# A change to a kernel

A Trainium2 kernel in Tile. Each change is traced through the code before it is run; then its result is given, and at the end why.

## The inputs

From the reference program:

~~~python
D_MODEL = 2048
BATCH = 1
SEQ = 256
DEPTH = 2
DEC_BATCH = 8
DEC_SEQ = 4
PAST_LEN = 2048
PAGE_SIZE = 128
N_META = 16
CONV_K = 4
CHUNK = 64
MIX_W = D_MODEL
GROUP_W = MIX_W // 4
N_HEADS_GRP = 4
HEAD_V = GROUP_W // N_HEADS_GRP
DN_DK = HEAD_V
GLA_DK = HEAD_V // 2
RET_DK = HEAD_V // 2
GLA_RANK = 16
GLA_TAU = 16
LRU_BLOCKS = N_HEADS_GRP
LRU_C = 8
ROPE_BASE = 10000.0
EPS = 1e-6
DN_QKV_W = 3 * N_HEADS_GRP * DN_DK
IN_SIZES = (DN_QKV_W, N_HEADS_GRP, N_HEADS_GRP, GROUP_W,
            N_HEADS_GRP * GLA_DK, N_HEADS_GRP * GLA_DK, GROUP_W, GLA_RANK,
            N_HEADS_GRP * RET_DK, N_HEADS_GRP * RET_DK, GROUP_W, MIX_W)
IN_W = sum(IN_SIZES)
kernel_name = 'hymba_delta_lru_gla_retention_step'
~~~

The reference program's inputs, by name, type and shape:

~~~text
x_prompt: float32 [1, 256, 2048]
x_sample: float32 [8, 4, 2048]
state_delta: float32 [2, 8, 4, 128, 128]
state_delta_conv: float32 [2, 8, 3, 1536]
state_lru: float32 [2, 8, 512]
state_lru_conv: float32 [2, 8, 3, 512]
state_gla: float32 [2, 8, 4, 64, 128]
state_ret: float32 [2, 8, 4, 64, 128]
meta_tokens: float32 [16, 2048]
norm_w: float32 [2, 2048]
w_in: float32 [2, 2048, 6168]
conv_a: float32 [2, 4, 1536]
a_log: float32 [2, 4]
dt_bias: float32 [2, 4]
norm_a: float32 [2, 128]
conv_b: float32 [2, 4, 512]
conv_b_bias: float32 [2, 512]
lru_wa: float32 [2, 4, 128, 128]
lru_ba: float32 [2, 512]
lru_wx: float32 [2, 4, 128, 128]
lru_bx: float32 [2, 512]
lru_lambda: float32 [2, 512]
gla_w2: float32 [2, 16, 256]
gla_b2: float32 [2, 256]
norm_c: float32 [2, 128]
w_out: float32 [2, 2048, 2048]
final_norm: float32 [2048]
~~~

## The kernel

This version passes the check below. Parts that the changes do not touch are left out, as marked.

~~~python
import math
from contextlib import ExitStack
import numpy as np
import concourse.bass as bass
import concourse.tile as tile
from concourse import mybir
from concourse._compat import with_exitstack
F32 = mybir.dt.float32
F32R = mybir.dt.float32r
U8 = mybir.dt.uint8
AF = mybir.ActivationFunctionType
ALU = mybir.AluOpType
PSUM = bass.MemoryType.PSUM
DRAM = bass.MemoryType.DRAM
L = 2
T = 304
TP = 272
KT = 16
NM = 16
NIN = 49
CH = [(0, 128), (128, 128), (256, 48)]
LEVELS = [64, 32, 16, 8, 4, 2, 1]
LN = {64: 256, 32: 256, 16: 256, 8: 272, 4: 272, 2: 304, 1: 304}
MLEV = [16, 8, 4, 2, 1]
def tile_order():
    o = [("small", 0)]
    def mat(m):
        for p in range(2):
            o.extend([(m + "q", p), (m + "k", p), (m + "v", 2 * p), (m + "v", 2 * p + 1)])
# ... lines 30 to 38 left out
KU = 4
HB = 4
RB = 4
NH = KT // KU
NW = 18
NN = 18
NS9 = 5
KEEP = 6
LATE = 19
RETIRE = 32
BACKLOG = 2
QUEUE = 2.5
MARGIN = 0.25
SLACK = 0.4
SLICED = ("levm", "cst", "par", "bufs", "cvo", "o", "xs")
BIG = ("xh", "xl", "xf")
FT = 4
SPARE = 6
GATES = [4, 5, 6, 7, 0, 1, 8, 9, 10, 11, 12, 13, 14, 15, 2, 3]
ORDER = tile_order()
def columns(kind, i):
    if kind == "conv":
        return (128 * i if i < 12 else 1544 + 128 * (i - 12)), 128
    base = {"gq": 2056, "gk": 2312, "gv": 2568, "rq": 3096, "rk": 3352, "rv": 3608, "gate": 4120}[kind]
    return base + 128 * i, 128
PC = {}
# ... lines 65 to 71 left out
NPAR = _n + 16
CC = {}
# ... lines 74 to 78 left out
NCST = _n
def seq_of(c, j):
    if c < 2:
        return 0, j
    return (0, j) if j < 16 else (1 + (j - 16) // 4, (j - 16) % 4)
def slot(u, j):
    if j < 16:
        return 32 * (j // 4) + 16 * u + 8 + j % 4
    b, t = (j - 16) // 4, (j - 16) % 4
    return 32 * (b % 4) + 16 * u + 4 * (b // 4) + t
def constants():
    f = np.float32
    c = np.zeros((128, NCST), f)
    def put(name, a):
        c[:, CC[name]:CC[name] + a.shape[1]] = a
    put("id", np.eye(128, dtype=f))
    mask = np.full((128, T), -1e30, f)
    diag = np.zeros((128, T), f)
    lev = np.zeros((128, len(MLEV), T), f)
    lg = np.log(f(1.0) - f(2.0) ** (f(-5.0) - np.arange(4, dtype=f))).astype(f)
    D = np.zeros((128, 4, T), f)
    FS = np.zeros((128, 2, T), f)
    TS = np.zeros((128, 3, 4), f)
# ... lines 102 to 139 left out
        for dst, src, n in ((0, 0, 4), (32, 4, 4), (64, 8, 16)):
# ... lines 141 to 144 left out
    pos = np.concatenate([np.arange(TP), np.tile(2048 + np.arange(4), 8)]).astype(f)
# ... lines 146 to 149 left out
    ret = np.stack([np.concatenate([rot, FS[:, p], D[:, 2 * p], D[:, 2 * p + 1]], 1) for p in range(2)])
# ... lines 151 to 160 left out
class Clocks:
    def __init__(self):
        self.t = dict.fromkeys("PAVGSD", 0.0)
        self.wrote, self.read, self.slot = {}, {}, {}
        self.ready = 0.0
        self.last = ""
    @property
    def pe(self):
        return self.t["P"]
    def key(self, ap):
        n = ap.tensor.name
        n = self.slot.get(n, n)
        if n.split("_")[0] in BIG:
            return n, ap.offset % (KT * T) // T
        return (n, ap.offset) if n.split("_")[0] in SLICED else n
    def seen(self, table, k, kind="-"):
        end, by = table.get(k, (0.0, kind))
        return end if by == kind else end + 0.1
    def free(self, ap):
        k = self.key(ap)
        return max(self.seen(self.wrote, k), self.seen(self.read, k))
    def settled(self, ap):
        return self.seen(self.wrote, self.key(ap)) + SLACK <= self.pe
    def op(self, kind, cost, outs, ins):
# ... lines 185 to 204 left out
        self.ready = max(self.ready, end + MARGIN)
def size(ap):
    n = 1
    for s in ap.shape[1:]:
        n *= s
    return n
def price(kind, name, n, ap, cols):
    if kind == "P":
        rate = 0.0009 if name == "transpose" else 0.00167 if cols is None else 0.000425
# ... lines 214 to 227 left out
class Engine:
    def __init__(self, real, kind, clocks):
        self.real, self.kind, self.clocks = real, kind, clocks
    def __getattr__(self, name):
        f = getattr(self.real, name)
        def call(*a, **k):
            r = f(*a, **k)
            aps = [x for x in a if hasattr(x, "tensor")]
            out = k["out"] if "out" in k else aps.pop(0)
            ins = aps + [v for q, v in k.items() if q != "out" and hasattr(v, "tensor")]
            cols = None if self.kind == "P" else sum(size(x) == 1 for x in ins)
            if self.kind == "P" and ins[0].dtype == F32R:
                cols = 1
            self.clocks.op(self.kind, price(self.kind, name, size(out), out, cols), [out], ins)
            return r
        return call
class Threads:
    def __init__(self, clocks):
        self.live, self.clocks = [], clocks
    def add(self, g, first=False):
        t = [g, self.clocks.ready]
        self.live.insert(0, t) if first else self.live.append(t)
    def poll(self, slack=BACKLOG):
        c = self.clocks
        for t in list(self.live):
            if t[1] > c.pe or max(c.t["A"], c.t["V"]) > c.pe + slack or c.t["S"] > c.pe + QUEUE:
                continue
            c.ready = 0.0
            try:
                next(t[0])
                t[1] = c.ready
            except StopIteration:
                self.live.remove(t)
    def idle(self):
        self.clocks.t["P"] += 0.2
        self.poll()
@with_exitstack
def trunk(ctx: ExitStack, tc: tile.TileContext, I, O):
    nc = tc.nc
    clk = Clocks()
    pe, act, dve, pool, sp = (Engine(e, k, clk) for e, k in ((nc.tensor, "P"), (nc.scalar, "A"), (nc.vector, "V"),
                                                             (nc.gpsimd, "G"), (nc.sync, "S")))
    mul, add, sub = ALU.mult, ALU.add, ALU.subtract
    table = [None]
    SETS = {AF.Exp: ("natural_log_exp_and_others",), AF.Ln: ("natural_log_exp_and_others",),
            AF.Silu: ("silu_and_others",), AF.Sigmoid: ("sigmoid_and_others",),
            AF.Tanh: ("sigmoid_and_others", "silu_and_others")}
    def tables(func):
        want = SETS.get(func)
        if want and table[0] not in want:
            nc.scalar.preload_act_table_set(want[0])
            clk.t["A"] += 1.3
            table[0] = want[0]
    def activ(out, in_, func, **kw):
        tables(func)
        act.activation(out, in_, func, **kw)
    def fetch(out, in_):
        sp.dma_start(out=out, in_=in_)
    def store(out, in_):
        r = clk.ready
        sp.dma_start(out=out, in_=in_)
        clk.ready = r
    def settled(*bs):
        while not all(clk.settled(b) for b in bs):
            yield
    one = ctx.enter_context(tc.tile_pool(name="one", bufs=1))
    wp = ctx.enter_context(tc.tile_pool(name="wp", bufs=3))
    two = ctx.enter_context(tc.tile_pool(name="two", bufs=2))
    pm = ctx.enter_context(tc.tile_pool(name="pm", bufs=2, space=PSUM))
    pb = ctx.enter_context(tc.tile_pool(name="pb", bufs=3, space=PSUM))
    dr = ctx.enter_context(tc.tile_pool(name="dr", bufs=1, space=DRAM))
    ctx.enter_context(tc.manual_schedule())
    cst = one.tile([128, NCST], F32, name="cst")
    par = one.tile([128, NPAR], F32, name="par")
    levm = one.tile([128, len(MLEV), T], U8, name="levm")
    ones = one.tile([128, 128], F32, name="ones")
    eps = one.tile([128, 4], F32, name="eps")
    def C(name, a=0, n=1):
        return cst[:, CC[name] + a:CC[name] + a + n]
    def PA(name, l, a=0, n=1):
        k = PC[name, l] if (name, l) in PC else PC[name]
        return par[:, k + a:k + a + n]
    ident = C("id", 0, 128)
    xh = one.tile([128, KT, T], F32R, name="xh", tag="xh")
    xl = one.tile([128, KT, T], F32R, name="xl")
    rstd = one.tile([128, T], F32, name="rstd")
    ssq = one.tile([128, T], F32, name="ssq")
    bufs = one.tile([128, 16, 24], F32, name="bufs")
    cvo = one.tile([128, 16, 27], F32, name="cvo")
    lst = one.tile([128, L, 4, 8], F32, name="lst")
    lso = one.tile([128, 4, 9], F32, name="lso")
    w2 = one.tile([128, L, 256], F32, name="w2")
    col = one.tile([128, 4, 3, 4], F32, name="col")
    rowt = one.tile([128, T], F32, name="rowt")
    coef = one.tile([128, 1], F32, name="coef")
    nlam = one.tile([128, 8], F32, name="nlam")
    glP = [one.tile([128, T], F32, name=f"glP{p}") for p in range(2)]
    zpad = [one.tile([128, 384], F32, name=f"z{i}") for i in range(2)]
    lx = {k: one.tile([128, 384], F32, name=f"lx{k}") for k in "de"}
    ktb = one.tile([112, 128], F32, name="ktb")
    vtb = one.tile([112, 128], F32, name="vtb")
    els = one.tile([128, 12], F32, name="els")
    tsb = one.tile([128, 4], F32, name="tsb")
    o_dram = dr.tile([128, KT, T], F32, name="o_dram")
    xs_dram = dr.tile([128, KT, T], F32, name="xs_dram")
    scr_rows = [dr.tile([8, T], F32, name=f"rows{l}") for l in range(L)]
    def place(i, dtype):
        return one.tile([128, T], dtype, name=f"m{i}", tag=f"m{i}")
# ... lines 336 to 338 left out
    wides = [[0.0, one.tile([128, 384], F32, name=f"g{i}")] for i in range(NW)]
    narrows = [[0.0, one.tile([128, T], F32, name=f"n{i}")] for i in range(NN)]
    spare, lent = [], {}
    S9s = [[0.0, one.tile([128, 9, 128], F32, name=f"s9_{i}")] for i in range(NS9)]
    at = {"e": 0}
    def lend(old):
        spare.clear()
        lent.clear()
        for i in range(2 * KT):
            b = place(i, F32)
            lent[id(b)] = i // 2
            spare.append([max([clk.pe] + [clk.free(t) for t in old]), b])
    def ripe(q):
        return [x for x in q if x[0] <= clk.pe]
    def choose(wide):
        w = ripe(wides)
        if wide:
            return wides, w
        m = [x for x in ripe(spare) if lent[id(x[1])] >= at["e"] - RETIRE]
        n = ripe(narrows)
        if m and (at["e"] < LATE or not n):
            return spare, sorted(m, key=lambda x: -lent[id(x[1])])
        return (narrows, n) if n else (wides, w if len(w) > KEEP else [])
    def take(n=1, wide=False):
        r = []
        while len(r) < n:
            q, c = choose(wide)
            if c:
                q.remove(c[0])
                r.append(c[0][1])
            else:
                yield
        return r if n > 1 else r[0]
    def take_now(wide=False):
        for _ in range(600):
            q, c = choose(wide)
            if c:
                q.remove(c[0])
                return c[0][1]
            bg.idle()
        raise RuntimeError("no buffer")
    def give(*bs):
        for b in bs:
            q = spare if id(b) in lent else wides if b.shape[1] == 384 else narrows
            q.append([clk.free(b), b])
    def claim(kt):
        i = GATES.index(kt)
        bs = [x for x in ripe(spare) if lent[id(x[1])] == i]
        if len(bs) < 2:
            return False
        for x in bs:
            spare.remove(x)
        mh[kt], ml[kt] = place(2 * i, F32R), place(2 * i + 1, F32R)
        return True
    def take9():
        while not ripe(S9s):
            yield
        x = min(ripe(S9s), key=lambda x: x[0])
        S9s.remove(x)
        return x[1]
    def give9(*bs):
        S9s.extend([clk.free(b), b] for b in bs)
    turn = {}
    def spin(t, tag, n):
        turn[tag] = (turn.get(tag, -1) + 1) % n
        clk.slot[t.tensor.name] = f"{tag}{turn[tag]}"
        return t
    def pt(tag):
        return spin(pb.tile([128, 512], F32, tag=tag, name=tag), tag, 3)
    def pmain():
        return spin(pm.tile([128, 512], F32, tag="main", name="main"), "main", 2)
    units = []
    for l in range(L):
        for ph, n in (("in", NIN), ("out", KT)):
            units += [(l, ph, e, q) for e in range(n) for q in range(NH) if ph == "out" or e or q == 0]
    units[:FT * NH + 1] = [(0, "in", e, q) for q in range(NH) for e in range(1, FT + 1)] + units[:1]
    raws, his, los = {}, {}, {}
    def load(u):
        if u >= len(units):
            return
        l, ph, e, q = units[u]
        raws[u] = spin(wp.tile([128, KU, 128], F32, tag="raw", name="raw", bufs=RB), "raw", RB)
        if ph == "in" and e == 0:
            store(raws[u], I["w_small"][l])
        else:
            store(raws[u], (I["w_in"][l, e - 1] if ph == "in" else I["w_out"][l, e])[:, KU * q:KU * q + KU, :])
    def split(u):
        if u >= len(units):
            return
        r = raws.pop(u)
        if units[u][1] == "in" and units[u][2] == 0:
            his[u] = los[u] = r
            return
        his[u] = spin(wp.tile([128, KU, 128], F32R, tag="hi", name="hi", bufs=HB), "hi", HB)
        los[u] = spin(wp.tile([128, KU, 128], F32R, tag="lo", name="lo", bufs=HB), "lo", HB)
        activ(his[u], r, AF.Copy)
        dve.tensor_sub(los[u], r, his[u].bitcast(F32))
    bg = Threads(clk)
    got = {}
    def need(*keys):
        while not all(k in got and (not hasattr(got[k], "tensor") or clk.settled(got[k])) for k in keys):
            yield
    def x_piece(l, kt, x):
        x_split(l, kt, x)
        squares(kt, x)
    def x_split(l, kt, x):
        nw = PA("nw", l, kt)
        activ(xh[:, kt, :], x, AF.Copy, scale=nw)
        dve.scalar_tensor_tensor(xl[:, kt, :], x, nw, xh[:, kt, :].bitcast(F32), op0=mul, op1=sub)
    def squares(kt, x, sq=None, last=False):
        a = ssq[:, T - x.shape[-1]:]
        if kt == 0:
            activ(a, x, AF.Square)
        else:
            if sq is None:
                sq = spin(two.tile([128, T], F32, tag="sq", name="sq"), "sq", 2)
            sq = sq[:, T - x.shape[-1]:]
            activ(sq, x, AF.Square)
            if last:
                return sq
            pool.tensor_add(a, a, sq)
    def finish_rstd(c0=0, more=None):
        ps = pt("e")
        r = rstd[:, c0:]
        pe.matmul(ps[:, c0:T], ones, ssq[:, c0:], start=True, stop=more is None)
        if more is not None:
            pe.matmul(ps[:, c0:T], ones, more, start=False, stop=True)
        activ(r, ps[:, c0:T], AF.Ln, scale=1.0 / 2048, bias=eps[:, 0:1])
        activ(r, r, AF.Exp, scale=-0.5)
    def seqs(t):
        return t[:, 275:331].rearrange("p (b s) -> p b s", s=7)
    def fours(t):
        return t[:, TP:T].rearrange("p (b s) -> p b s", s=4)
    def evac_conv(l, i, ps):
        ct = spin(two.tile([128, 332], F32, tag="ct", name="ct", bufs=3), "ct", 3)
        out = take_now()
        sv = seqs(ct)
        pool.memset(ct[:, 0:3], 0.0)
        pool.tensor_copy(out=sv[:, :, 0:3], in_=bufs[:, i, :].rearrange("p (b s) -> p b s", s=3))
        dve.tensor_mul(ct[:, 3:275], ps[:, 0:TP], rstd[:, 0:TP])
        dve.tensor_mul(sv[:, :, 3:7], fours(ps), fours(rstd))
        pool.tensor_copy(out=cvo[:, i, 0:3], in_=ct[:, 272:275])
        pool.tensor_copy(out=cvo[:, i, 3:27].rearrange("p (b s) -> p b s", s=3), in_=sv[:, :, 4:7])
        bg.add(conv_taps(l, i, ct, out), first=True)
    def conv_taps(l, i, ct, out):
        yield
        sv = seqs(ct)
        acc = spin(two.tile([128, 332], F32, tag="acc", name="acc"), "acc", 2)
# ... lines 487 to 499 left out
    def evac_plain(key, ps, scale=None, c0=0):
        t = take_now(key[0] in ("gk", "rk"))
        if scale is None:
            dve.tensor_mul(t[:, c0:T], ps[:, c0:T], rstd[:, c0:])
        else:
            dve.scalar_tensor_tensor(t[:, :T], ps[:, :T], scale, rstd, op0=mul, op1=mul)
        got[key] = t
    def rows_thread(l):
# ... lines 508 to 516 left out
        R = slice(0, 64)
# ... lines 518 to 529 left out
        dve.tensor_scalar(a[R, :T], a[R, :T], coef[R, 0:1], None, op0=mul)
        dve.tensor_tensor_scan(rowt[0:4, :], C("rm", 0, T)[0:4], a[0:4, :T], 0.0, op0=mul, op1=add)
        yield
        v = fours(rowt[0:4])
        dve.tensor_sub(b[0:4, 0:32].rearrange("p (b s) -> p b s", s=4),
                       v[:, :, 3:4].to_broadcast([4, 8, 4]), v)
        activ(rowt[32:36, :], a[32:36, :T], AF.Copy)
        for c0, n in ((0, 128), (128, 128), (256, 16)):
            activ(rowt[64:68, c0:c0 + n], rowt[0:4, c0:c0 + n], AF.Identity, scale=-1.0,
                  bias=rowt[0:4, c0 + n - 1:c0 + n])
        yield
        activ(rowt[64:68, TP:T], b[0:4, 0:32], AF.Copy)
        yield
        store(scr_rows[l][0:4, :], rowt[0:4, :])
        store(scr_rows[l][4:8, :], rowt[32:36, :])
        yield
        ps = pt("e")
        for c, (c0, n) in enumerate(CH):
            pe.transpose(ps[:n, 128 * c:128 * c + 96], rowt[0:96, c0:c0 + n], ident[0:96, 0:96])
        for c, (c0, n) in enumerate(CH):
            q = lambda k: ps[:n, 128 * c + 32 * k:128 * c + 32 * k + 4]
# ... lines 551 to 577 left out
    def stash(l, kt, o):
        if at["e"] > RETIRE and len(ripe(narrows)) >= SPARE:
            got["o", l, kt] = o
        else:
            store(o_dram[:, kt, :], o[:, :T])
            give(o)
            got["o", l, kt] = None
    def spots(x, u, rows, src):
        x = x[rows].rearrange("p (j g w) -> p j g w", j=3, g=4)
        src = src[rows, 256:304].rearrange("p (j g t) -> p j g t", j=3, g=4)
        for j, c in ((0, 8), (1, 0), (2, 4)):
            pool.tensor_copy(out=x[:, j, :, 16 * u + c:16 * u + c + 4], in_=src[:, j])
    def reads(tag, x, S9):
        ps = pt(tag)
        for j in (1, 2, 0):
            for g in range(4):
                pe.matmul(ps[32 * g:32 * g + 32, 0:128], x[:, 128 * j + 32 * g:128 * j + 32 * g + 32],
                          S9[:, 4 * j - 3 + g if j else 0, :], start=j == 1, stop=j == 0)
        return ps[:, 0:128]
    def state_update(tag, lhsT, vm, S9):
        k = lhsT.shape[0]
        for p0, n in ((0, 4), (4, 4), (8, 1)):
            ps = pt(tag)
            pe.matmul(ps[:, :128 * n], lhsT, vm[:k, p0:p0 + n, :], start=True, stop=True)
            dve.tensor_add(S9[:, p0:p0 + n, :], S9[:, p0:p0 + n, :],
                           ps[:, :128 * n].rearrange("p (b v) -> p b v", v=128))
            yield
    def spread(vm, v, rows):
        pool.tensor_mul(vm[:rows], v[:rows, None, :].to_broadcast([rows, 9, 128]),
                        C("m9", 0, 9)[:rows, :, None].to_broadcast([rows, 9, 128]))
    def o_norm(tag, l, kt, ot, sq, wcol, scale, bias, lnscale):
        ps = pt(tag)
        pe.matmul(ps[:, :T], ones, sq[:, :T], start=True, stop=True)
        activ(sq[:, :T], ps[:, :T], AF.Ln, scale=scale, bias=bias)
        activ(sq[:, :T], sq[:, :T], AF.Exp, scale=-0.5, bias=lnscale)
        yield
        if wcol is None:
            dve.tensor_mul(ot[:, :T], ot[:, :T], sq[:, :T])
        else:
            dve.scalar_tensor_tensor(ot[:, :T], ot[:, :T], wcol, sq[:, :T], op0=mul, op1=mul)
        yield from settled(ot)
        stash(l, kt, ot)
    LNC = math.log(128.0 ** -0.5)
    def delta_thread(l, p, tag):
        hs = (2 * p, 2 * p + 1)
        yield from need(("rows", l))
        dk = dr.tile([2, 128, 320], F32, tag="dk", name="dk", bufs=4)
        dx = dr.tile([20, 1024], F32, tag="dx", name="dx", bufs=4)
        K, Q, V, KN, VB, KTL, Eb, AT, qe, egl = ({} for _ in range(10))
        yield from need(*[("conv", l, k + h) for h in hs for k in (0, 4, 8)])
        GB = yield from take(2)
        BB = yield from take(2, True)
        yield from settled(scr_rows[l])
        for h in range(2):
            fetch(GB[h][:, :T], scr_rows[l][hs[h]:hs[h] + 1, :].to_broadcast([128, T]))
            fetch(BB[h][:, :T], scr_rows[l][4 + hs[h]:5 + hs[h], :].to_broadcast([128, T]))
            for d, k in ((K, 4), (Q, 0), (V, 8)):
                d[h] = got.pop(("conv", l, k + hs[h]))
                activ(d[h][:, :T], d[h][:, :T], AF.Silu)
            yield
        KN = dict(enumerate((yield from take(2, True))))
# ... lines 639 to 646 left out
            activ(s[h][:, :T], s[h][:, :T], AF.Exp, scale=-0.5)
            pool.memset(KN[h][:, T:384], 0.0)
            yield
        for h in range(2):
            dve.tensor_mul(KN[h][:, :T], K[h][:, :T], s[h][:, :T])
            give(K[h], s[h])
            qe[h] = yield from take()
            activ(qe[h][:, :T], GB[h][:, :T], AF.Exp)
            activ(BB[h][:, :T], BB[h][:, :T], AF.Exp)
            pool.tensor_add(GB[h][:, :T], GB[h][:, :T], C("mask", 0, T))
            yield
        for h in range(2):
            for src, d, k in ((V, VB, 1), (KN, KTL, 3)):
                d[h] = yield from take(1, True)
                ps = pt(tag)
                for c, (c0, n) in enumerate(CH):
                    pe.transpose(ps[:n, 128 * c:128 * c + 128], src[h][:, c0:c0 + n], ident)
                for c, (c0, n) in enumerate(CH):
                    activ(d[h][:n, 128 * c:128 * c + 128], ps[:n, 128 * c:128 * c + 128], AF.Copy,
                          scale=col[:n, k, c, hs[h]:hs[h] + 1])
                if src is V:
                    give(V[h])
                yield
            egl[h] = one.tile([128, 11], F32, tag=f"egl{p}{h}", name="egl")
# ... lines 671 to 674 left out
            for c, (c0, n) in enumerate(CH):
                activ(e[:, c0:c0 + n], GB[h][:, c0:c0 + n], AF.Exp, bias=col[:, 0, c, hs[h]:hs[h] + 1])
            give(GB[h])
            yield
            pool.tensor_mul(BB[h][:, :T], BB[h][:, :T], e[:, :T])
            pool.memset(BB[h][:, T:320], 0.0)
            AT[h] = e
            yield
        BM = BB
        for h in range(2):
            ps1, ps2 = pt(tag), pt(tag)
            for c, (c0, n) in enumerate(CH):
                k = KN[h][:, 128 * c:128 * c + 128]
                pe.matmul(ps1[:, c0:c0 + n], k, KN[h][:, c0:c0 + n], start=True, stop=True)
                pe.matmul(ps2[:, c0:c0 + n], k, Q[h][:, c0:c0 + n], start=True, stop=True)
            dve.tensor_mul(BM[h][:, :T], ps1[:, :T], BM[h][:, :T])
            dve.tensor_mul(AT[h][:, :T], ps2[:, :T], AT[h][:, :T])
            activ(Q[h][:, :T], Q[h][:, :T], AF.Square)
            yield from settled(BM[h])
            store(dk[h], BM[h][:, :320])
        yield from settled(dk[0], dk[1])
        yield
        big = []
        for _ in range(3):
            big.append((yield from take9()))
        fl = [t.rearrange("p a b -> p (a b)") for t in big]
        bk = fl[0][0:80, :1024].rearrange("p (j i) -> p j i", i=32)
        xk = fl[1][0:80, :256].rearrange("p (m i) -> p m i", i=32)
        tk = fl[2][0:80, :256]
        for h in range(2):
            for c in range(3):
                na = 4 if c < 2 else 2
                src = dk[h]
                ap = bass.AP(tensor=src.tensor, offset=src.offset + 128 * c,
                             ap=[[32 * 320 + 32, na], [320, 32], [1, 32]])
                p0 = 10 * h + 4 * c
                sp.dma_start(out=bk[p0:p0 + na], in_=ap)
            clk.ready = 0.0
            yield
        sp.dma_start(out=fl[1][0:80, :256], in_=I["xid"])
        yield
        for r in range(1, 4):
            sp.dma_start(out=fl[0][20 * r:20 * r + 20, :1024], in_=fl[0][0:20, :1024])
        yield
        for j in range(31):
            n, m = 31 - j, j // 4 + 1
            tv = tk[:, :n * m].rearrange("p (m i) -> p m i", m=m)
            pool.tensor_mul(tv, bk[:, j:j + 1, j + 1:32].to_broadcast([80, m, n]),
                            xk[:, 0:m, j:j + 1].to_broadcast([80, m, n]))
            pool.tensor_sub(xk[:, 0:m, j + 1:32], xk[:, 0:m, j + 1:32], tv)
            if j % 3 == 2:
                yield
        yield from settled(fl[1])
        src = dx[0:20]
        for r in range(4):
            store(bass.AP(tensor=src.tensor, offset=src.offset + 32 * r, ap=[[1024, 20], [128, 8], [1, 32]]),
                  xk[20 * r:20 * r + 20])
        give9(*big)
        XB = yield from take(1, True)
        yield from settled(dx)
        xb = XB[:, :192].rearrange("p (h c i) -> p h c i", h=2, c=3)
        xt = XB[:, 192:384].rearrange("p (h c i) -> p h c i", h=2, c=3)
        pool.memset(XB[64:128, 0:192], 0.0)
        for h in range(2):
            src = dx[10 * h:10 * h + 10]
            sp.dma_start(out=xb[:, h, 0:2, :], in_=bass.AP(tensor=src.tensor, offset=src.offset,
                                                          ap=[[32, 128], [4096, 2], [1, 32]]))
            sp.dma_start(out=xb[0:64, h, 2, :], in_=bass.AP(tensor=src.tensor, offset=src.offset + 8192,
                                                            ap=[[32, 64], [1, 32]]))
        UF = dict(enumerate((yield from take(2, True))))
        MS = yield from take(1, True)
        X6 = yield from take()
        x6 = X6[:, :256].rearrange("p (h c i) -> p h c i", h=2, c=2)
        for h in range(2):
            pool.memset(UF[h], 0.0)
        pool.memset(X6[0:64, 0:256], 0.0)
        uf = {h: UF[h].rearrange("p (c i) -> p c i", c=3) for h in range(2)}
        yield
        dve.transpose(out=XB[:, 192:384], in_=XB[:, 0:192])
        for h in range(2):
            for a in range(4):
                nch = 3 if a < 2 else 2
                pool.tensor_copy(out=uf[h][32 * a:32 * a + 32, 0:nch, 32 * a:32 * a + 32],
                                 in_=xb[32 * a:32 * a + 32, h, 0:nch, :])
        yield
        activ(x6[0:32, :, :, 0:32], xt[0:32, :, 0:2, :], AF.Copy)
        activ(x6[32:64, :, :, 32:64], xt[32:64, :, 0:2, :], AF.Copy)
        bm = lambda h, a, b, c, n: BM[h][a:a + n, 128 * c + b:128 * c + b + n]
        ms = MS[:, :128].rearrange("p (h c i) -> p h c i", h=2, c=2)
        ms2 = MS[:, 128:384].rearrange("p (h c i) -> p h c i", h=2, c=2)
# ... lines 765 to 789 left out
        activ(ms2[64:128], va[64:128], AF.Copy)
        give(*BM)
        yield
        pa = pt(tag)
# ... lines 794 to 796 left out
        for h in range(2):
            activ(uf[h][0:64, 0:2, 64:128], va[0:64, h], AF.Copy, scale=-1.0)
        give(MS, XB, X6)
        VN, SS, S9 = {}, {}, {}
        for h in range(2):
            VN[h] = yield from take(1, True)
            SS[h] = yield from take()
            S9[h] = yield from take9()
            store(S9[h][:, 1:9, :], I["s_delta"][l, hs[h]])
        yield
        ch = lambda t, c, n=128: t[:n, 128 * c:128 * c + 128]
        ps = pt(tag)
# ... lines 809 to 838 left out
        LQ, SL = {}, {}
# ... lines 840 to 857 left out
        VM = {}
# ... lines 859 to 866 left out
        for h in range(2):
# ... lines 868 to 882 left out
            yield
            yield from o_norm(tag, l, hs[h], sel, lq, PA("na", l), 1e-6, eps[:, 1:2], eps[:, 2:3])
            give(lq)
        for h in range(2):
            yield from state_update(tag, ch(KTL[h], 2, 48), VM[h], S9[h])
            give(KTL[h])
            yield from settled(S9[h])
            store(O["p_delta"][l, hs[h]], S9[h][:, 0, :])
            store(O["s_delta"][l, hs[h]], S9[h][:, 1:9, :])
            give9(VM[h])
            give9(S9[h])
    def lru_thread(l, tag):
        yield from need(*[("conv", l, 12 + n) for n in range(4)])
        wb = yield from take9()
        wlru = wb.rearrange("p a b -> p (a b)")[:, :1024].rearrange("p (n t d) -> p n t d", n=4, t=2)
        fetch(wlru, I["w_lru"][l])
        x = [got.pop(("conv", l, 12 + n)) for n in range(4)]
        activ(nlam[:, 0:4], PA("lam", l, 0, 4), AF.Abs)
        activ(nlam[:, 0:4], nlam[:, 0:4], AF.Exp, scale=-1.0)
# ... lines 902 to 905 left out
        dve.tensor_scalar(nlam[:, 0:4], nlam[:, 0:4], 8.0, None, op0=mul)
        dve.tensor_scalar(nlam[:, 4:8], nlam[:, 0:4], -1.0, None, op0=mul)
        r, i, t = {}, {}, {}
        yield
        for n in range(4):
            r[n], i[n] = yield from take(2)
            ps1, ps2 = pt(tag), pt(tag)
            pe.matmul(ps1[:, :T], wlru[:, n, 0], x[n][:, :T], start=True, stop=True)
            pe.matmul(ps2[:, :T], wlru[:, n, 1], x[n][:, :T], start=True, stop=True)
            activ(r[n][:, :T], ps1[:, :T], AF.Sigmoid, bias=PA("lba", l, n))
            activ(i[n][:, :T], ps2[:, :T], AF.Sigmoid, bias=PA("lbx", l, n))
            if n:
                pool.tensor_mul(x[n - 1][:, :T], x[n - 1][:, :T], i[n - 1][:, :T])
            yield
        give9(wb)
        pool.tensor_mul(x[3][:, :T], x[3][:, :T], i[3][:, :T])
        yield
# ... lines 923 to 956 left out
        for n in range(4):
            pool.tensor_copy(out=lso[:, n, :], in_=t[n][:, 271:304:4])
            yield from settled(t[n])
            stash(l, 4 + n, t[n])
        yield
        store(O["lru"][l], lso)
    def pair_thread(l, p, m, tag):
        if m == "g":
            yield from need(("glP", l))
        yield from need((m + "q", l, p))
        if m == "r":
            tab = yield from take(2)
            tb = yield from take9()
            tq = tb.rearrange("p a b -> p (a b)")
            store(tq[:, :3 * T], I["ret"][p][:, :3 * T])
            for h in range(2):
                store(tab[h][:, :T], I["ret"][p][:, (3 + h) * T:(4 + h) * T])
            cos, sin, fs = (tq[:, k * T:k * T + T] for k in range(3))
        yield from need((m + "k", l, p))
        if m == "r":
            sw = yield from take(2)
            for t, s in zip((got["rq", l, p], got["rk", l, p]), sw):
                for b in range(0, 128, 32):
                    sp.dma_start(out=s[b:b + 32, :T], in_=t[b ^ 32:(b ^ 32) + 32, :T])
                clk.ready = 0.0
                yield
            yield from settled(*sw)
            yield
        yield from need((m + "v", l, 2 * p), (m + "v", l, 2 * p + 1))
        Q, K = got.pop((m + "q", l, p)), got.pop((m + "k", l, p))
        V = [got.pop((m + "v", l, 2 * p + h)) for h in range(2)]
        S9 = yield from take9()
        store(S9[:, 1:9, :], I["s_gla" if m == "g" else "s_ret"][l, p])
        qe = yield from take()
        kt = (yield from take()) if m == "g" else None
        AT = yield from take(2)
        VT = yield from take(2, True)
        if m == "g":
            P_ = glP[p]
            activ(qe[:, :T], P_, AF.Exp, scale=-1.0 / 16)
            dve.tensor_scalar(els[:, 0:2], P_[:, 127:256:128], -1.0 / 16, None, op0=mul)
            dve.tensor_scalar(els[:, 2:11], P_[:, 271:304:4], -1.0 / 16, None, op0=mul)
            dve.tensor_sub(fours(kt), fours(P_), fours(P_)[:, :, 3:4].to_broadcast([128, 8, 4]))
            pool.memset(K[:, T:384], 0.0)
            yield
# ... lines 1002 to 1036 left out
        else:
            D = yield from take()
            E = yield from take()
# ... lines 1040 to 1055 left out
            def gram(k):
                s = LEVELS[k]
                n = LN[s]
                Z = zpad[k % 2]
# ... lines 1060 to 1097 left out
        KTL = yield from take()
        ps, ps2 = pt(tag), pt(tag)
        src = kt if m == "g" else K
# ... lines 1101 to 1123 left out
        SS = yield from take()
# ... lines 1125 to 1165 left out
        give(sq, sel, SS, qe, *VT)
        yield from state_update(tag, ktb, vm, S9)
        nm = "gla" if m == "g" else "ret"
        yield from settled(S9)
        store(O["p_" + nm][l, p], S9[:, 0, :])
        store(O["s_" + nm][l, p], S9[:, 1:9, :])
        give9(vm)
        give9(S9)
    def skip(l):
        return NM if l == L - 1 else 0
    def gate_thread(l):
        c0 = skip(l)
        for k0 in range(0, KT, 2):
            ks = GATES[k0:k0 + 2]
            for kt in ks:
                while at["e"] < RETIRE or not claim(kt):
                    yield
            os_ = {}
            for kt in ks:
                yield from need(("o", l, kt))
                os_[kt] = got.pop(("o", l, kt))
                if os_[kt] is None:
                    os_[kt] = yield from take()
                    yield from settled(o_dram[:, kt, :])
                    fetch(os_[kt][:, :T], o_dram[:, kt, :])
            yield from need(*[("gate", l, kt) for kt in ks])
            gs = {kt: got.pop(("gate", l, kt)) for kt in ks}
            for kt in ks:
                activ(gs[kt][:, c0:T], gs[kt][:, c0:T], AF.Silu)
            yield
            for kt in ks:
                pool.tensor_mul(gs[kt][:, c0:T], gs[kt][:, c0:T], os_[kt][:, c0:T])
            yield
            for kt in ks:
                activ(mh[kt][:, c0:], gs[kt][:, c0:T], AF.Copy)
            yield
            for kt in ks:
                dve.tensor_sub(ml[kt][:, c0:], gs[kt][:, c0:T], mh[kt][:, c0:].bitcast(F32))
                give(gs[kt], os_[kt])
                got["m", l, kt] = 1
    def level_masks():
        yield from need(("conv", 0, 5))
        for k in range(len(MLEV)):
            b = yield from take()
            fetch(b[:, :T], I["lev"][:, k, :])
            yield
            pool.tensor_copy(out=levm[:, k, :], in_=b[:, :T])
            give(b)
            yield
    def mixers(l):
        if l:
            lend([*mh.values(), *ml.values()])
        def chain():
            yield from rows_thread(l)
            for m in "gr":
                for p in range(2):
                    yield from pair_thread(l, p, m, "e")
        def deltas():
            for p in range(2):
                yield from delta_thread(l, p, "d")
        bg.add(gate_thread(l))
        bg.add(deltas())
        bg.add(chain())
        bg.add(lru_thread(l, "e"))
    nc.scalar.preload_act_table_set("silu_and_others")
    table[0] = "silu_and_others"
    def load_x(k, n):
        for j in range(k, k + n):
            store(xin[j], I["x"][:, j, :])
    load_x(0, 1)
    store(par, I["par"])
    load(0)
    load_x(1, 1)
    load_x(2, 2)
    for u in range(1, RB):
        load(u)
    load_x(KU, KU)
    for t, v in ((ones, 1.0), (eps[:, 0:1], 1e-6), (eps[:, 1:2], 1e-12),
                 (eps[:, 2:3], LNC), (eps[:, 3:4], 1e-37), (rowt, 0.0), (col, 0.0),
                 (lx["d"], 0.0), (lx["e"], 0.0), (ktb, 0.0),
                 (vtb, 0.0), (zpad[0], 0.0), (zpad[1], 0.0)):
        pool.memset(t, v)
    for kt in range(KU):
        x_split(0, kt, xin[kt])
        if kt < HB - 1:
            split(kt)
            load(kt + RB)
    for kt in range(KU):
        squares(kt, xin[kt], sqs[kt % 6])
    def begin(u):
        kt = KU + u
        if kt < KT:
            x_split(0, kt, xin[kt])
        split(u + HB - 1)
        load(u + HB - 1 + RB)
        if kt < KT:
            squares(kt, xin[kt], sqs[kt % 6])
        if u % KU == 0 and u < 2 * KU:
            load_x(2 * KU + u, KU)
        if u == 5:
            store(cst, I["cst"])
            store(bufs, I["bufs"][0])
            store(lst, I["s_lru"])
            store(w2[64:80], I["w2"])
            store(tsb[64:112, :], I["cst"][0:48, CC["TS"] + 8:CC["TS"] + 12])
        if kt == KT:
            lend(xin + sqs)
            bg.add(level_masks())
    ys, xres, main, normed, xf = [], {}, {}, set(), None
    def evac_out(l, e, ps, xf):
        xb = xres.pop(e)
        xr = xb[:, skip(l):T]
        dve.tensor_add(xr, ps[:, skip(l):T], xr)
        if l == 0:
            store(xs_dram[:, e, :], xr)
            x_piece(1, e, xr)
            give(xb)
        else:
            ys.append(squares(e, xr, last=e == KT - 1))
            dve.tensor_scalar(xf[:, e, NM:], xr, PA("fn", 0, e), None, op0=mul)
            give(xb)
    for u, (l, ph, e, q) in enumerate(units):
        if u <= KT - KU:
            begin(u)
        else:
            split(u + HB - 1)
            load(u + HB - 1 + RB)
        if ph == "in" and q == 0:
            if u == 0 or units[u - 1][0] < l:
                mixers(l)
            at["e"] = e
        if ph == "out" and q == 0:
# ... lines 1298 to 1300 left out
            if e == 0 and l == L - 1:
                xf = one.tile([128, KT, T], F32, name="xf", tag="xh")
            if e == 0:
                while not all(("m", l, k) in got for k in range(KT)):
                    bg.idle()
            for k in ((0, 1) if e == 0 else (e + 1,)):
                if k < KT:
                    xres[k] = take_now()
                    store(xres[k][:, :T], (I["x"] if l == 0 else xs_dram)[:, k, :])
        if q == 0:
            main[e] = pt("d") if 2 <= u <= FT * NH else pmain()
# ... lines 1312 to 1361 left out
OUTS = {"y": (128, KT, T - NM), "p_delta": (L, 4, 128, 128), "s_delta": (L, 4, 128, 8, 128),
        "cv": (L, 128, 16, 27), "lru": (L, 128, 4, 9), "p_gla": (L, 2, 128, 128), "s_gla": (L, 2, 128, 8, 128),
        "p_ret": (L, 2, 128, 128), "s_ret": (L, 2, 128, 8, 128)}
def pack(i):
# ... lines 1366 to 1384 left out
    p = np.zeros((128, NPAR), f)
    def put(name, l, a):
        k = PC[name, l] if (name, l) in PC else PC[name]
        p[:a.shape[0], k:k + a.shape[1]] = a
# ... lines 1389 to 1401 left out
    xid = np.zeros((4, 20, 8, 32), f)
# ... lines 1403 to 1417 left out
def unpack(r):
    y = r["y"].transpose(2, 1, 0).reshape(288, 2048)
    cv = r["cv"].reshape(L, 128, 16, 9, 3).transpose(0, 3, 4, 2, 1).reshape(L, 9, 3, 2048)
    lru = r["lru"].transpose(0, 3, 2, 1).reshape(L, 9, 512)
    mat = lambda a: a.reshape(L, 4, -1, 8, 128).transpose(0, 3, 1, 2, 4)
    pm = lambda a: a.reshape(L, 1, 4, -1, 128)
    out = (y[None, 0:256], y[256:].reshape(8, 4, 2048),
           pm(r["p_delta"]), cv[:, 0:1, :, :1536], lru[:, 0:1], cv[:, 0:1, :, 1536:], pm(r["p_gla"]), pm(r["p_ret"]),
           mat(r["s_delta"]), cv[:, 1:, :, :1536], lru[:, 1:], cv[:, 1:, :, 1536:], mat(r["s_gla"]), mat(r["s_ret"]))
    return tuple(np.ascontiguousarray(a) for a in out)
def kernel(**inputs):
# ... lines 1429 to 1433 left out
    I = {k: nc.dram_tensor(f"in_{k}_dram", v.shape, mybir.dt.from_np(v.dtype), kind="ExternalInput").ap()
         for k, v in packed.items()}
    O = {k: nc.dram_tensor(f"out_{k}_dram", s, F32, kind="ExternalOutput").ap() for k, s in OUTS.items()}
# ... lines 1437 to 1441 left out
~~~

## The check

Each version is built for the chip and then run in the instruction-level simulator with its race detector on. The run must end, and the outputs must be finite and agree with the reference within bounds. A version can fail by a data race, a semaphore race, a deadlock, NaN or inf, wrong values, a read of memory that it has not written, or a refusal by the build. The simulator fills memory that was never written with NaN and refuses most reads of bytes that still belong to an earlier tile. Tile gives a tile its slot at its first write; tiles of one tag take their slots in the order in which the code first writes them, while other ready work may be reordered; a deadlock over slots is found when the kernel is built.

## Change 1, to the kernel above

~~~diff
--- before.py
+++ after.py
@@ -250,7 +250,7 @@
     def poll(self, slack=BACKLOG):
         c = self.clocks
         for t in list(self.live):
-            if t[1] > c.pe or max(c.t["A"], c.t["V"]) > c.pe + slack or c.t["S"] > c.pe + QUEUE:
+            if t[1] > c.pe or max(c.t["A"], c.t["V"]) > c.pe + slack:
                 continue
             c.ready = 0.0
             try:
@@ -281,12 +281,17 @@
     def activ(out, in_, func, **kw):
         tables(func)
         act.activation(out, in_, func, **kw)
-    def fetch(out, in_):
-        sp.dma_start(out=out, in_=in_)
     def store(out, in_):
         r = clk.ready
         sp.dma_start(out=out, in_=in_)
         clk.ready = r
+    def put(out, in_):
+        r = clk.ready
+        while clk.t["S"] > clk.pe + QUEUE:
+            clk.ready = 0.0
+            yield
+        clk.ready = max(clk.ready, r)
+        store(out, in_)
     def settled(*bs):
         while not all(clk.settled(b) for b in bs):
             yield
@@ -412,7 +417,7 @@
         for ph, n in (("in", NIN), ("out", KT)):
             units += [(l, ph, e, q) for e in range(n) for q in range(NH) if ph == "out" or e or q == 0]
     units[:FT * NH + 1] = [(0, "in", e, q) for q in range(NH) for e in range(1, FT + 1)] + units[:1]
-    raws, his, los = {}, {}, {}
+    raws, wholes, his, los = {}, {}, {}, {}
     def load(u):
         if u >= len(units):
             return
@@ -432,7 +437,10 @@
         his[u] = spin(wp.tile([128, KU, 128], F32R, tag="hi", name="hi", bufs=HB), "hi", HB)
         los[u] = spin(wp.tile([128, KU, 128], F32R, tag="lo", name="lo", bufs=HB), "lo", HB)
         activ(his[u], r, AF.Copy)
-        dve.tensor_sub(los[u], r, his[u].bitcast(F32))
+        wholes[u] = r
+    def low(u):
+        if u in wholes:
+            dve.tensor_sub(los[u], wholes.pop(u), his[u].bitcast(F32))
     bg = Threads(clk)
     got = {}
     def need(*keys):
@@ -540,8 +548,8 @@
         yield
         activ(rowt[64:68, TP:T], b[0:4, 0:32], AF.Copy)
         yield
-        store(scr_rows[l][0:4, :], rowt[0:4, :])
-        store(scr_rows[l][4:8, :], rowt[32:36, :])
+        yield from put(scr_rows[l][0:4, :], rowt[0:4, :])
+        yield from put(scr_rows[l][4:8, :], rowt[32:36, :])
         yield
         ps = pt("e")
         for c, (c0, n) in enumerate(CH):
@@ -579,7 +587,7 @@
         if at["e"] > RETIRE and len(ripe(narrows)) >= SPARE:
             got["o", l, kt] = o
         else:
-            store(o_dram[:, kt, :], o[:, :T])
+            yield from put(o_dram[:, kt, :], o[:, :T])
             give(o)
             got["o", l, kt] = None
     def spots(x, u, rows, src):
@@ -616,7 +624,7 @@
         else:
             dve.scalar_tensor_tensor(ot[:, :T], ot[:, :T], wcol, sq[:, :T], op0=mul, op1=mul)
         yield from settled(ot)
-        stash(l, kt, ot)
+        yield from stash(l, kt, ot)
     LNC = math.log(128.0 ** -0.5)
     def delta_thread(l, p, tag):
         hs = (2 * p, 2 * p + 1)
@@ -629,8 +637,8 @@
         BB = yield from take(2, True)
         yield from settled(scr_rows[l])
         for h in range(2):
-            fetch(GB[h][:, :T], scr_rows[l][hs[h]:hs[h] + 1, :].to_broadcast([128, T]))
-            fetch(BB[h][:, :T], scr_rows[l][4 + hs[h]:5 + hs[h], :].to_broadcast([128, T]))
+            yield from put(GB[h][:, :T], scr_rows[l][hs[h]:hs[h] + 1, :].to_broadcast([128, T]))
+            yield from put(BB[h][:, :T], scr_rows[l][4 + hs[h]:5 + hs[h], :].to_broadcast([128, T]))
             for d, k in ((K, 4), (Q, 0), (V, 8)):
                 d[h] = got.pop(("conv", l, k + hs[h]))
                 activ(d[h][:, :T], d[h][:, :T], AF.Silu)
@@ -647,6 +655,7 @@
             activ(s[h][:, :T], s[h][:, :T], AF.Exp, scale=-0.5)
             pool.memset(KN[h][:, T:384], 0.0)
             yield
+        yield from settled(*GB, *BB)
         for h in range(2):
             dve.tensor_mul(KN[h][:, :T], K[h][:, :T], s[h][:, :T])
             give(K[h], s[h])
@@ -691,7 +700,7 @@
             dve.tensor_mul(AT[h][:, :T], ps2[:, :T], AT[h][:, :T])
             activ(Q[h][:, :T], Q[h][:, :T], AF.Square)
             yield from settled(BM[h])
-            store(dk[h], BM[h][:, :320])
+            yield from put(dk[h], BM[h][:, :320])
         yield from settled(dk[0], dk[1])
         yield
         big = []
@@ -708,14 +717,12 @@
                 ap = bass.AP(tensor=src.tensor, offset=src.offset + 128 * c,
                              ap=[[32 * 320 + 32, na], [320, 32], [1, 32]])
                 p0 = 10 * h + 4 * c
-                sp.dma_start(out=bk[p0:p0 + na], in_=ap)
-            clk.ready = 0.0
-            yield
-        sp.dma_start(out=fl[1][0:80, :256], in_=I["xid"])
-        yield
+                yield from put(bk[p0:p0 + na], ap)
+        yield from put(fl[1][0:80, :256], I["xid"])
+        yield from settled(fl[0])
         for r in range(1, 4):
-            sp.dma_start(out=fl[0][20 * r:20 * r + 20, :1024], in_=fl[0][0:20, :1024])
-        yield
+            yield from put(fl[0][20 * r:20 * r + 20, :1024], fl[0][0:20, :1024])
+        yield from settled(*fl[:2])
         for j in range(31):
             n, m = 31 - j, j // 4 + 1
             tv = tk[:, :n * m].rearrange("p (m i) -> p m i", m=m)
@@ -727,20 +734,20 @@
         yield from settled(fl[1])
         src = dx[0:20]
         for r in range(4):
-            store(bass.AP(tensor=src.tensor, offset=src.offset + 32 * r, ap=[[1024, 20], [128, 8], [1, 32]]),
-                  xk[20 * r:20 * r + 20])
+            yield from put(bass.AP(tensor=src.tensor, offset=src.offset + 32 * r,
+                                   ap=[[1024, 20], [128, 8], [1, 32]]), xk[20 * r:20 * r + 20])
         give9(*big)
         XB = yield from take(1, True)
+        pool.memset(XB[64:128, 0:192], 0.0)
         yield from settled(dx)
         xb = XB[:, :192].rearrange("p (h c i) -> p h c i", h=2, c=3)
         xt = XB[:, 192:384].rearrange("p (h c i) -> p h c i", h=2, c=3)
-        pool.memset(XB[64:128, 0:192], 0.0)
         for h in range(2):
             src = dx[10 * h:10 * h + 10]
-            sp.dma_start(out=xb[:, h, 0:2, :], in_=bass.AP(tensor=src.tensor, offset=src.offset,
-                                                          ap=[[32, 128], [4096, 2], [1, 32]]))
-            sp.dma_start(out=xb[0:64, h, 2, :], in_=bass.AP(tensor=src.tensor, offset=src.offset + 8192,
-                                                            ap=[[32, 64], [1, 32]]))
+            yield from put(xb[:, h, 0:2, :], bass.AP(tensor=src.tensor, offset=src.offset,
+                                                     ap=[[32, 128], [4096, 2], [1, 32]]))
+            yield from put(xb[0:64, h, 2, :], bass.AP(tensor=src.tensor, offset=src.offset + 8192,
+                                                      ap=[[32, 64], [1, 32]]))
         UF = dict(enumerate((yield from take(2, True))))
         MS = yield from take(1, True)
         X6 = yield from take()
@@ -749,7 +756,7 @@
             pool.memset(UF[h], 0.0)
         pool.memset(X6[0:64, 0:256], 0.0)
         uf = {h: UF[h].rearrange("p (c i) -> p c i", c=3) for h in range(2)}
-        yield
+        yield from settled(XB)
         dve.transpose(out=XB[:, 192:384], in_=XB[:, 0:192])
         for h in range(2):
             for a in range(4):
@@ -802,7 +809,7 @@
             VN[h] = yield from take(1, True)
             SS[h] = yield from take()
             S9[h] = yield from take9()
-            store(S9[h][:, 1:9, :], I["s_delta"][l, hs[h]])
+            yield from put(S9[h][:, 1:9, :], I["s_delta"][l, hs[h]])
         yield
         ch = lambda t, c, n=128: t[:n, 128 * c:128 * c + 128]
         ps = pt(tag)
@@ -887,15 +894,15 @@
             yield from state_update(tag, ch(KTL[h], 2, 48), VM[h], S9[h])
             give(KTL[h])
             yield from settled(S9[h])
-            store(O["p_delta"][l, hs[h]], S9[h][:, 0, :])
-            store(O["s_delta"][l, hs[h]], S9[h][:, 1:9, :])
+            yield from put(O["p_delta"][l, hs[h]], S9[h][:, 0, :])
+            yield from put(O["s_delta"][l, hs[h]], S9[h][:, 1:9, :])
             give9(VM[h])
             give9(S9[h])
     def lru_thread(l, tag):
         yield from need(*[("conv", l, 12 + n) for n in range(4)])
         wb = yield from take9()
         wlru = wb.rearrange("p a b -> p (a b)")[:, :1024].rearrange("p (n t d) -> p n t d", n=4, t=2)
-        fetch(wlru, I["w_lru"][l])
+        yield from put(wlru, I["w_lru"][l])
         x = [got.pop(("conv", l, 12 + n)) for n in range(4)]
         activ(nlam[:, 0:4], PA("lam", l, 0, 4), AF.Abs)
         activ(nlam[:, 0:4], nlam[:, 0:4], AF.Exp, scale=-1.0)
@@ -906,7 +913,7 @@
         dve.tensor_scalar(nlam[:, 0:4], nlam[:, 0:4], 8.0, None, op0=mul)
         dve.tensor_scalar(nlam[:, 4:8], nlam[:, 0:4], -1.0, None, op0=mul)
         r, i, t = {}, {}, {}
-        yield
+        yield from settled(wb)
         for n in range(4):
             r[n], i[n] = yield from take(2)
             ps1, ps2 = pt(tag), pt(tag)
@@ -957,9 +964,9 @@
         for n in range(4):
             pool.tensor_copy(out=lso[:, n, :], in_=t[n][:, 271:304:4])
             yield from settled(t[n])
-            stash(l, 4 + n, t[n])
-        yield
-        store(O["lru"][l], lso)
+            yield from stash(l, 4 + n, t[n])
+        yield
+        yield from put(O["lru"][l], lso)
     def pair_thread(l, p, m, tag):
         if m == "g":
             yield from need(("glP", l))
@@ -968,25 +975,23 @@
             tab = yield from take(2)
             tb = yield from take9()
             tq = tb.rearrange("p a b -> p (a b)")
-            store(tq[:, :3 * T], I["ret"][p][:, :3 * T])
+            yield from put(tq[:, :3 * T], I["ret"][p][:, :3 * T])
             for h in range(2):
-                store(tab[h][:, :T], I["ret"][p][:, (3 + h) * T:(4 + h) * T])
+                yield from put(tab[h][:, :T], I["ret"][p][:, (3 + h) * T:(4 + h) * T])
             cos, sin, fs = (tq[:, k * T:k * T + T] for k in range(3))
         yield from need((m + "k", l, p))
         if m == "r":
             sw = yield from take(2)
             for t, s in zip((got["rq", l, p], got["rk", l, p]), sw):
                 for b in range(0, 128, 32):
-                    sp.dma_start(out=s[b:b + 32, :T], in_=t[b ^ 32:(b ^ 32) + 32, :T])
-                clk.ready = 0.0
-                yield
+                    yield from put(s[b:b + 32, :T], t[b ^ 32:(b ^ 32) + 32, :T])
             yield from settled(*sw)
             yield
         yield from need((m + "v", l, 2 * p), (m + "v", l, 2 * p + 1))
         Q, K = got.pop((m + "q", l, p)), got.pop((m + "k", l, p))
         V = [got.pop((m + "v", l, 2 * p + h)) for h in range(2)]
         S9 = yield from take9()
-        store(S9[:, 1:9, :], I["s_gla" if m == "g" else "s_ret"][l, p])
+        yield from put(S9[:, 1:9, :], I["s_gla" if m == "g" else "s_ret"][l, p])
         qe = yield from take()
         kt = (yield from take()) if m == "g" else None
         AT = yield from take(2)
@@ -1167,8 +1172,8 @@
         yield from state_update(tag, ktb, vm, S9)
         nm = "gla" if m == "g" else "ret"
         yield from settled(S9)
-        store(O["p_" + nm][l, p], S9[:, 0, :])
-        store(O["s_" + nm][l, p], S9[:, 1:9, :])
+        yield from put(O["p_" + nm][l, p], S9[:, 0, :])
+        yield from put(O["s_" + nm][l, p], S9[:, 1:9, :])
         give9(vm)
         give9(S9)
     def skip(l):
@@ -1187,12 +1192,12 @@
                 if os_[kt] is None:
                     os_[kt] = yield from take()
                     yield from settled(o_dram[:, kt, :])
-                    fetch(os_[kt][:, :T], o_dram[:, kt, :])
+                    yield from put(os_[kt][:, :T], o_dram[:, kt, :])
             yield from need(*[("gate", l, kt) for kt in ks])
             gs = {kt: got.pop(("gate", l, kt)) for kt in ks}
             for kt in ks:
                 activ(gs[kt][:, c0:T], gs[kt][:, c0:T], AF.Silu)
-            yield
+            yield from settled(*os_.values(), *gs.values())
             for kt in ks:
                 pool.tensor_mul(gs[kt][:, c0:T], gs[kt][:, c0:T], os_[kt][:, c0:T])
             yield
@@ -1207,8 +1212,8 @@
         yield from need(("conv", 0, 5))
         for k in range(len(MLEV)):
             b = yield from take()
-            fetch(b[:, :T], I["lev"][:, k, :])
-            yield
+            yield from put(b[:, :T], I["lev"][:, k, :])
+            yield from settled(b)
             pool.tensor_copy(out=levm[:, k, :], in_=b[:, :T])
             give(b)
             yield
@@ -1249,6 +1254,8 @@
         x_split(0, kt, xin[kt])
         if kt < HB - 1:
             split(kt)
+            if kt < HB - 2:
+                low(kt)
             load(kt + RB)
     for kt in range(KU):
         squares(kt, xin[kt], sqs[kt % 6])
@@ -1256,6 +1263,7 @@
         kt = KU + u
         if kt < KT:
             x_split(0, kt, xin[kt])
+        low(u + HB - 2)
         split(u + HB - 1)
         load(u + HB - 1 + RB)
         if kt < KT:
@@ -1288,6 +1296,7 @@
         if u <= KT - KU:
             begin(u)
         else:
+            low(u + HB - 2)
             split(u + HB - 1)
             load(u + HB - 1 + RB)
         if ph == "in" and q == 0:
~~~

### Trace

1. The hunks, in order.
- `poll`: drops the `c.t["S"] > c.pe + QUEUE` test; only build-time bookkeeping.
- `fetch` removed, generator `put` added: waits for the modelled SP clock, then `store`.
- `wholes` added; `split` keeps the ACT write of `his`, and new `low` makes the DVE write of `los`. Tags raw, hi and lo.
- `rows_thread`, `stash`, `o_norm`, `lru_thread`, `pair_thread`, `gate_thread` and `level_masks`: DMAs through `put`, with added `settled`.
- `delta_thread`: the same for GB, BB, dk, fl, dx, XB and S9; the memset of `XB[64:128, 0:192]` moves above `settled(dx)`.
- Prologue, `begin` and the main loop: `low` placed beside `split`.

2. Is `los` written before it is read? The prologue runs `split(0)`, `low(0)`, `split(1)`, `low(1)`, `split(2)`. At u=0, `begin` runs `low(2)`, `split(3)`, `load(7)`; at u=1, `low(3)`, `split(4)`, `load(8)`. In the middle, u=100 runs `low(102)`, `split(103)`, `load(107)`. Unit u reads `los[u]`, written at step u-2. Near the end, `if u in wholes` skips absent units. The small unit sets `his[u] = los[u] = r` and never enters `wholes`. Every unit is covered once.

3. Lo slots: HB=4. `los[u+3]` is first written in `low` at step u+1, and its predecessor `los[u-1]` was last read by the matmuls of unit u-1. First writes stay in ascending u, so the tag order is unchanged. `his` keeps its old place.

4. Raw slots: RB=4. At step u, `load(u+7)` needs the slot of raw u+3, whose last reader is now `low(u+3)` at step u+1, later in the code than the load. Can a DMA wait on a reader written later? The passing code already does so: with the small unit at u=16, `load(20)` comes at u=13 and needs a slot while raws 16 to 19 hold all four, raw 16 still to be read by the matmuls of unit 16 and the others by splits later in the code. Waiting on a later accessor is therefore handled.

5. The new dependence runs from SP to DVE. A cycle forms if a DVE instruction between `load(u+7)` and `low(u+3)` depends on a DMA queued behind that load. Prologue: `load(6)` waits for `low(2)`; before it on DVE stand `x_split` 3 and 4, whose `xin` pieces 0..7 were loaded ahead of `load(6)`. At u=0, `load_x(8, 4)` follows `load(7)`, which waits for `low(3)` at u=1; `x_split` there reads `xin[5]`. `xin[8]` is first read at u=4. At u=4, `load_x(12, 4)` sits behind `load(11)`, waiting for `low(7)` at u=5, where `x_split` reads `xin[9]`. At u=5, `cst`, `bufs` and the others sit behind `load(12)`, waiting for `low(8)` at u=6; `bufs` is first needed by a conv evacuation at q=3, from u=12. No cycle there.

6. At the small unit, `load(20)` waits until one of raws 16 to 19 is released. `low(17)` at u=15 reads raw 17, loaded at u=10, and `split(17)` at u=14 likewise, so PE reaches unit 16. In layer 1 the small unit is u=193+64=257; its load comes at u=253 and, if slots go in turn, the load that takes its slot, 261, at u=254. The residual for e=15 was fetched at e=14, ahead of that. This closes as in the passing code.

7. Threads inside an ordinary unit: a DMA through `put` and its DVE consumer would both have to fall before the next `low`. One unit is about 12 matmuls of 304 columns at 0.000425 per column, roughly 1.55 µs on `clk.pe`. The Trainium skill puts a DMA's fixed cost near 2 µs, and the added waits (`settled(*GB, *BB)`, `settled(fl[0])`, `settled(wb)`, `settled(XB)`, `settled(*fl[:2])`, `settled(b)`, `settled(*os_.values(), *gs.values())`) hold consumers until the modelled end plus 0.5. Part of `price` is left out, so the modelled DMA time cannot be confirmed. Normally the consumer lands at least one unit later, after `low`.

8. `bg.idle()` advances `clk.pe` by 0.2 without crossing a unit. At out e=0, `load(u+7)` has been queued and `low(u+3)` has not. If `gate_thread` there issued the `o_dram` fetch and reached `dve.tensor_sub(ml[kt]...)`, that subtraction would depend on a DMA behind the blocked load. Does this happen? The fetch precedes `need(("gate", l, kt))`, so it is issued while earlier gates are still computed; the last pair, (2, 3), comes from the second delta, and `stash` keeps such an output in SBUF when `at["e"] > RETIRE` and six narrows are ripe. The window then holds only Silu, multiply, copy and subtract. The residual DMAs are queued after the idle loop and are read at q=3, three `low` calls later. The printed lines give no certain trip through the cycle. It remains the main risk.

9. Generator conversions: `stash` now yields, and its visible callers, `o_norm` and `lru_thread`, use `yield from`. Any call in the left-out part of `pair_thread` is unseen. Every printed `fetch` is replaced. `constants` and `pack` have their own local `put`, in other functions. In `put`, `clk.ready` is saved and restored by maximum, so no earlier estimate is lost; the DMA's own is dropped by `store`, where `fetch` kept it.

10. New yields between operations: the second `scr_rows` store may now come a poll later, and `delta_thread` still waits for `need(("rows", l))`, whose setting line is left out but lies after the stores. The `sw` loop reads `got["rq", l, p]` without popping, and `zip` holds both tiles. `give9(*big)` still follows the four `dx` puts and `give(o)` follows its store. No printed PSUM tile is held across a new `put`: in `rows_thread` the puts precede `pt("e")`, and in `delta_thread` the S9 puts precede `ps = pt(tag)`.

11. XB: the memset covers partitions 64..127, columns 0..191, and the DMAs then write c=0,1 on all partitions and c=2 on 0..63. Memset first, DMAs second, as before; the zeros for c=2 on 64..127 survive, and the transpose reads only written bytes.

12. Does removing the S test break any ordering? It is a decision made while building; data dependencies come from Tile's tracking, so no wait disappears. Endless `put` loops end because `clk.pe` advances in units and in `idle`.

13. Weighing: values, coverage and slot order hold. The riskiest new access is `load(u+7)` over raw u+3 before `low(u+3)`; the prologue and ordinary units close through `low(u + HB - 2)` at the next step. The only remaining path to failure is a slot deadlock in an idle window, possible but not shown. The forecast is a pass.

Verdict before the run: it passes the check (chance of passing: 69 in 100).

### Result

The version deadlocked.

~~~text
DeadlockException: Deadlock detected!
Tile raw_5812 (needed by I-5813, InstDMACopy from kernel.py::234) is waiting for a slot of tag 'raw' (without tag= or offset=, a tile's tag is its name) of pool 'wp' (bufs=4); all of that tag's slots are held by raw_5711, raw_5734, raw_5755, raw_5780.
Tile d_5901 (needed by I-5902, InstMatmult from kernel.py::234) is waiting for a slot of tag 'd' (without tag= or offset=, a tile's tag is its name) of pool 'pb' (bufs=3); all of that tag's slots are held by d_5854, d_5865, d_5883.
If the tiles on a line above must be live at the same time, raise bufs= for their tag or give some of them another tag.
  line 1446, in kernel: with tile.TileContext(nc) as tc:
~~~

## Trying a fix

The SP line stops at raw_5812: its four slots are held by raw_5711, raw_5734, raw_5755 and raw_5780. The PE line stops at d_5901: d_5854, d_5865 and d_5883 still await readers. The change moved the last read of raw u+3 into `low(u+3)` at step u+1, but `load(u + HB - 1 + RB)`, at step u, already claims that slot. Thread work polled between them can depend on a DMA queued behind the load and keep DVE from reaching `low`, directly or through PE and ACT. Step 8 saw this window; the `d` tiles likely belong to the delta thread. A load must follow the `low` that frees its slot, in the prologue, `begin` and main loop alike. A fifth raw slot would need unproved space.

~~~diff
--- before.py
+++ after.py
@@ -1257,5 +1257,5 @@
             if kt < HB - 2:
                 low(kt)
-            load(kt + RB)
+                load(kt + RB)
     for kt in range(KU):
         squares(kt, xin[kt], sqs[kt % 6])
@@ -1266,5 +1266,5 @@
         low(u + HB - 2)
         split(u + HB - 1)
-        load(u + HB - 1 + RB)
+        load(u + HB - 2 + RB)
         if kt < KT:
             squares(kt, xin[kt], sqs[kt % 6])
@@ -1299,5 +1299,5 @@
             low(u + HB - 2)
             split(u + HB - 1)
-            load(u + HB - 1 + RB)
+            load(u + HB - 2 + RB)
         if ph == "in" and q == 0:
             if u == 0 or units[u - 1][0] < l:
~~~

Step u now issues `low(u+2)` before `load(u+6)`, so both readers of the reused raw tile precede the load. The prologue loads 4 and 5, and `begin(0)` loads 6, leaving no gap. Each load still precedes its split by three steps. The small unit remains the exception: loads 20 and 261 still come before the matmuls of units 16 and 257, by two steps instead of three. Changed poll timing could expose an unseen fault, but a pass is likely. Chance of passing: 82 in 100.

The patched version passed the check.

The passing run, which was not on a chip, supports the reordering at all three places as one patch; it does not identify the thread DMA or the consumer in the ring. No call of `bg.poll` in the main loop is printed, so that part of the ring cannot be read from the code shown. The patch cures the fault for the check and keeps the delayed `low`, giving up one step of load lead. "Each load still precedes its split by three steps" hides this: before the patch an ordinary load led by four. Loads 20 and 261 still precede their slots' last readers.

## Why change 1 failed

A load may reuse a raw slot safely when every reader of the earlier tile already stands before it in the code. The slot rule supplies the wait; the code's order, taken as kept on each engine under `tc.manual_schedule()`, decides whether it can end. Before the change `split(u+3)` held both readers and stood before `load(u+7)`. Only around the small units, read by matmuls, was that protection missing.

On a chip. The build stops while the instructions are being ordered, so no program exists and nothing reaches a chip.

The trace in hindsight. Step 4 had the fact, "later in the code than the load", and dismissed it with "Waiting on a later accessor is therefore handled". One safe case, the small unit, proves only that such a wait need not deadlock.

Step 7 then took an ordinary unit as safe because consumers "normally" land a unit later. That rests on modelled time, and step 13 repeats it, unproved, as "ordinary units close". `settled` compares with `clk.pe`, which `idle` raises by 0.2 without reaching another `low`, and `take_now` calls `bg.idle()` up to 600 times inside a unit. Step 8 looked at `idle` only before out e=0 and only at `gate_thread`; it never followed `delta_thread` and its `pt(tag)` slots.

Step 6's "the load that takes its slot, 261, at u=254" is right in its step by u+7, but not in the slot, since `low(258)` at u=256 frees that of raw 258 before the matmuls of unit 257 free theirs; and by the same count the load of unit 257 comes at u=250, not at u=253. The patched version moves these two loads to u=255 and u=251.

To carry over. When one reader of a rotating tile is moved later, check that the load reusing its slot is still written after that reader; if not, list the DMAs queued behind that load and what the engine of the late reader needs from them, directly or through other engines, including code emitted in idle loops.
